# A change to a kernel

A Trainium2 kernel in raw Bass. Each change is traced through the code before it is run; then its result is given, and at the end why.

## The inputs

From the reference program:

~~~python
D_MODEL = 1024
BATCH = 1
SEQ = 256
DEPTH = 2
GRID_W = 64
CTX_LEN = 256
HEAD_DIM = 64
N_MOD = 6
NORM_EPS = 1e-6
ROPE_BASE = 10000.0
BLOCK = 128
HY_GROUPS = 4
HY_WIDTH = HY_GROUPS * HEAD_DIM
HY_ORDER = 2
HY_BANDS = 16
HY_EMB_DIM = 1 + 2 * HY_BANDS
HY_FILTER_WIDTH = 64
HY_SHORT_CONV = 3
HY_DECAY_MIN = 3.07
HY_DECAY_MAX = 15.35
WA_Q_HEADS = 8
WA_KV_HEADS = 2
WA_GROUP = WA_Q_HEADS // WA_KV_HEADS
WINDOW = 128
DA_HEADS = 4
DA_QK_DIM = 32
DA_V_DIM = 2 * DA_QK_DIM
DA_LAMBDA_BASE = 0.8
DA_LAMBDA_AMP = 0.6
DA_LAMBDA_RATE = 0.3
HY_COLS = (HY_ORDER + 1) * HY_WIDTH
WA_Q_COLS = WA_Q_HEADS * HEAD_DIM
WA_KV_COLS = WA_KV_HEADS * HEAD_DIM
WA_COLS = WA_Q_COLS + 2 * WA_KV_COLS
DA_QK_COLS = DA_HEADS * 2 * DA_QK_DIM
DA_COLS = 2 * DA_QK_COLS + DA_HEADS * DA_V_DIM
IN_COLS = HY_COLS + WA_COLS + DA_COLS
MIX_WIDTH = HY_WIDTH + WA_Q_COLS + DA_HEADS * DA_V_DIM
PEER_HEADS = 8
N_KEYS = 128
N_EXPERTS = N_KEYS * N_KEYS
PEER_TOPK = 16
PEER_QDIM = 256
~~~

The reference program's inputs, by name, type and shape:

~~~text
x: float32 [1, 256, 1024]
c: float32 [1, 1024]
ctx: float32 [1, 256, 1024]
c_ctx: float32 [1024]
w_mod: float32 [2, 1024, 6144]
b_mod: float32 [2, 6144]
norm1_g: float32 [2, 1024]
w_in: float32 [2, 1024, 2304]
hy_conv_w: float32 [2, 3, 768]
hy_conv_b: float32 [2, 768]
hy_w1: float32 [2, 33, 64]
hy_b1: float32 [2, 64]
hy_freq: float32 [2, 64]
hy_w2: float32 [2, 64, 64]
hy_b2: float32 [2, 64]
hy_w3: float32 [2, 64, 1024]
hy_decay: float32 [2, 2, 2, 256]
hy_bias: float32 [2, 2, 256]
wa_sink: float32 [2, 8]
da_lq1: float32 [2, 32]
da_lk1: float32 [2, 32]
da_lq2: float32 [2, 32]
da_lk2: float32 [2, 32]
da_norm_g: float32 [2, 64]
w_out: float32 [2, 1024, 1024]
norm2_g: float32 [2, 1024]
peer_wq: float32 [2, 1024, 2048]
peer_keys: float32 [2, 8, 2, 128, 128]
peer_u: float32 [2, 16384, 1024]
peer_v: float32 [2, 16384, 1024]
final_g: float32 [1024]
~~~

## The kernel

This version passes the check below. Parts that the changes do not touch are left out, as marked.

~~~python
import math
from contextlib import ExitStack
import concourse.bass as bass
import numpy as np
from concourse import mybir
F32 = mybir.dt.float32
U32 = mybir.dt.uint32
ALU = mybir.AluOpType
ACT = mybir.ActivationFunctionType
AX = mybir.AxisListType.X
P = 128
D = 1024
KD = D // P
SEQ = 256
LAYERS = 2
GRID_W = 64
EPS = 1e-6
HYW = 256
HY_COLS = 3 * HYW
FW = 64
EMB = 33
IN_COLS = 2304
WA0 = HY_COLS
DA0 = 1536
WA_HEADS, WA_KV = 8, 2
WA_SCALE = 64 ** -0.5
DA_HEADS = 4
DA_SCALE = 32 ** -0.5
HEADS = 8
TOPK = 16
NKEYS = 128
NEXP = NKEYS * NKEYS
NMOD_CHUNKS = 48
LOW = -3.0e38
BANKS = 6
AHEAD = 3
SLOTS = 4
SLOT_W = 3072
U_SLOTS, V_SLOTS, G_SLOTS = 8, 4, 4
C1 = 6.28125
C2 = 2.0 * math.pi - C1
ROUND = 12582912.0
PI_IN = 3.1415925
def lam_init_of(layer):
    return 0.8 - 0.6 * math.exp(-0.3 * layer)
def q_tiles(layer):
    return 4 if layer < LAYERS - 1 else 2
def streams(layer):
    return q_tiles(layer) // 2
LOADS = []
for _l in range(LAYERS):
    LOADS += [("mod", _l, n) for n in range(16)]
    LOADS += [("in", _l, n) for n in range(6)]
    LOADS += [("out", _l, n) for n in range(4)]
    LOADS += [("q", _l, n) for n in range(8)]
LOAD_AT = {key: n for n, key in enumerate(LOADS)}
def proj_units(layer):
    return [(c, t) for c in range(6) for t in range(4 if (layer < LAYERS - 1 or c >= 3) else 2)]
def attention_maps(layer):
    out = []
    for t in range(q_tiles(layer)):
        out += [("wa", t, h, 0) for h in range(WA_HEADS)]
        out += [("da", t, h, m) for h in range(DA_HEADS) for m in range(2)]
    return out
def stat_column(kind, t, h, m):
    return t * WA_HEADS + h if kind == "wa" else 32 + (t * DA_HEADS + h) * 2 + m
def has_pv(unit):
    return unit[0] == "wa" or unit[3] == 1
GROUPS = []
def _group(key, engine):
    GROUPS.append((key, engine))
def _plan():
    flip = ("dve", "act")
    for l in range(LAYERS):
        _group(("flt1", l), "dve")
        for n in range(16):
            _group(("mod", l, n), "dve")
            if n == 1:
                _group(("flt2", l), "dve")
            if n == 3:
                for tt in range(2):
# ... lines 82 to 100 left out
        def score(n):
            _group(("s", l, n), "dve" if maps[n][0] == "wa" and maps[n][1] < 2 else "act")
        for n in range(AHEAD):
            score(n)
# ... lines 105 to 111 left out
        for t in range(q_tiles(l)):
            for n in range(4):
                _group(("wo", l, n, t), "dve")
            if t > 0:
                for half in range(2):
                    _group(("h2T", l, t - 1, half), "act")
        for half in range(2):
            _group(("h2T", l, q_tiles(l) - 1, half), "act")
        for hp in range(2 * HEADS + 1):
            if hp < 2 * HEADS:
# ... lines 122 to 125 left out
GROUP_AT = {key: n for n, (key, _) in enumerate(GROUPS)}
FREED_COUNT = []
# ... lines 128 to 131 left out
LAST_USE = {}
# ... lines 133 to 141 left out
SQ_BEFORE = [l + sum(q_tiles(k) for k in range(l)) for l in range(LAYERS + 1)]
HEADS_BEFORE = [sum(HEADS * q_tiles(k) for k in range(l)) for l in range(LAYERS + 1)]
def build(nc, A, out):
    ctx = ExitStack()
    with ctx:
        def sb(name, shape, dt=F32):
            return ctx.enter_context(nc.sbuf_tensor("t_" + name, shape, dt))
        def sem(name):
            return ctx.enter_context(nc.semaphore(name))
# ... lines 151 to 155 left out
        ring = sb("ring", [P, SLOTS * SLOT_W])
        area_b = sb("area_b", [P, 6144])
        hT = area_h[:, :].rearrange("p (k t) -> p k t", k=KD)
        yre = area_h[:, 0:1024].rearrange("p (m n) -> p m n", m=2)
        yim = area_h[:, 1024:2048].rearrange("p (m n) -> p m n", m=2)
        z_buf = area_h[:, 2048:3072].rearrange("p (t s c) -> p t s c", t=2, s=2)
        hy_tmp = area_h[:, 3072:3584]
        hy_bias = area_h[:, 3584:4096].rearrange("p (o c) -> p o c", o=2)
        proj = area_p[:, :].rearrange("p (t c) -> p t c", t=4)
        junk = area_p[:, 0:D]
        scores = area_p[:, 0:4 * 2048]
        head_sc = area_p[:, 8192:8704].rearrange("p (b a k) -> p b a k", b=2, a=2)
        f_sum = area_a[:, 0:1024].rearrange("p (t n) -> p t n", t=2)
        f_dif = area_a[:, 1024:2048].rearrange("p (t n) -> p t n", t=2)
        f_win = area_a[:, 2048:3072]
        f_dec = area_a[:, 3072:4096]
        f_hw = area_a[:, 4096:4608]
        qkT = area_a[:, :].rearrange("p (b t) -> p b t", b=9)
        res_tmp = area_a[:, 0:256]
        qT = area_a[:, 0:1024].rearrange("p (b t) -> p b t", b=2)
        o_acc = area_a[:, 0:4096].rearrange("p (t n) -> p t n", t=4)
        diag = area_a[:, 4096:4608].rearrange("p (g n) -> p g n", g=G_SLOTS)
        w3_sb = area_y[0:FW, 0, :]
        f_arg = area_y[0:FW, 1, 0:256]
        f_rnd = area_y[0:FW, 1, 256:512]
        f_z1 = area_y[0:FW, 1, 512:768]
        f_z2 = area_y[0:FW, 1, 768:1024]
        conv_w = area_y[:, 0:3, :].rearrange("p a (b c) -> p (a b c)", b=1).rearrange("p (j c) -> p j c", j=4)
        u_prev = area_b[:, 0:3072].rearrange("p (t c) -> p t c", t=4)
        u_next = area_b[:, 3072:6144].rearrange("p (t c) -> p t c", t=4)
        p_buf = area_b[:, 0:2048].rearrange("p (n k) -> p n k", n=4)
        pT_buf = area_b[:, 2048:3072].rearrange("p (n k) -> p n k", n=2)
        rope_1 = area_a[:, 0:640]
        rope_2 = area_a[:, 640:1280]
        mod_rows = area_b[0:2, :]
        bmod_rows = area_p[0:2, 1024:7168]
        g2_rows = area_p[0:2, 7168:8192]
        da_sq = area_b[:, 4352:5376].rearrange("p (t c) -> p t c", t=4)
        gate_bc = area_b[:, 0:2048].rearrange("p (s n) -> p s n", s=2)
        a2_bc = area_b[:, 2048:4096].rearrange("p (s n) -> p s n", s=2)
        b2_bc = area_b[:, 4096:6144].rearrange("p (s n) -> p s n", s=2)
        keysT = area_b[:, 2048:4096].rearrange("p (h k) -> p h k", h=16)
        dot_junk = area_b[:, 4096:5120]
        cand = area_b[:, 5120:5376]
        cand2 = area_b[:, 5376:5632]
        onehot = area_b[:, 5632:5888]
        sc_left = area_b[:, 5888:6144].rearrange("p (a k) -> p a k", a=2)
        final_g = area_b[:, 2048:3072]
        y_flat = area_y[:, :, :].rearrange("p t n -> p (t n)")
        def wslot(key):
            s = LOAD_AT[key] % SLOTS
            return ring[:, s * SLOT_W:(s + 1) * SLOT_W]
        u_rows = [ring[:, n * D:(n + 1) * D] for n in range(U_SLOTS)]
        v_rows = [ring[:, (U_SLOTS + n) * D:(U_SLOTS + n + 1) * D] for n in range(V_SLOTS)]
        ident = sb("ident", [P, P])
        dft_c = sb("dft_c", [P, 2, 256])
        dft_s = sb("dft_s", [P, 2, 256])
        dft_i = sb("dft_i", [P, 2, 256])
        dft_cn = sb("dft_cn", [P, 2, P])
        dft_s0 = sb("dft_s0", [P, 2, P])
        cols = sb("cols", [P, 6])
        feat = sb("feat", [EMB, 256])
        rope = sb("rope", [P, 2, 192])
        mask = sb("mask", [P, 2, 512])
        iota16 = sb("iota16", [P, TOPK])
        c_raw = sb("c_raw", [P, KD * 2])
        c_tmp = sb("c_tmp", [P, KD * 2])
        c_act = sb("c_act", [P, KD, 2])
        g1 = sb("g1", [P, LAYERS, KD])
        sinks = sb("sinks", [P, LAYERS, WA_HEADS])
        nsinks = sb("nsinks", [P, LAYERS, WA_HEADS])
        lam_v = sb("lam_v", [P, 4, LAYERS * 32])
        lam_p = sb("lam_p", [P, 2, LAYERS * 32])
        lam_s = sb("lam_s", [P, 2, LAYERS])
        lam_n = sb("lam_n", [P, LAYERS])
        dag = sb("dag", [P, LAYERS, 64])
        fcol = sb("fcol", [FW, LAYERS, 3])
        w1_sb = sb("w1_sb", [EMB, LAYERS, FW])
        w2_sb = sb("w2_sb", [FW, LAYERS, FW])
        spec = sb("spec", [P, 5, 512])
        modc = sb("modc", [P, 2 * KD, 2])
        a1 = sb("a1", [P, KD, 2])
        ss = sb("ss", [P, 4])
        ms = sb("ms", [P, 4])
        rstd = sb("rstd", [P, 4])
# ... lines 241 to 262 left out
        gate = sb("gate", [P, 2, TOPK])
        idx_u = [sb(f"idx_u{b}", [P, TOPK], U32) for b in range(2)]
        idx_v = [sb(f"idx_v{b}", [P, TOPK], U32) for b in range(2)]
        dots = sb("dots", [P, 2, TOPK])
        gel = sb("gel", [P, 2, TOPK])
        wgt = sb("wgt", [P, 2, TOPK])
        bank = [ctx.enter_context(nc.psum_tensor(f"bank{b}", [P, 512], F32)) for b in range(8)]
        mod_scr = nc.dram_tensor("mod_scr", (LAYERS, 2, 6 * D), F32, kind="Internal").ap()
        u_scr = nc.dram_tensor("u_scr", (LAYERS, 2, SEQ + 2, HY_COLS), F32, kind="Internal").ap()
# ... lines 272 to 323 left out
        gate_exp = sem("gate_exp")
        idx_ready = sem("idx_ready")
        idxv_ready = sem("idxv_ready")
        u_in = [sem(f"u_in{n}") for n in range(U_SLOTS)]
        v_in = [sem(f"v_in{n}") for n in range(V_SLOTS)]
        dot_done = sem("dot_done")
        gelu_done = sem("gelu_done")
        w_ready = sem("w_ready")
        diag_ready = sem("diag_ready")
        v_used = sem("v_used")
        acc_done = sem("acc_done")
        gate_r = sem("gate_r")
        gate_done = sem("gate_done")
# ... lines 337 to 340 left out
        def wait_group(eng, key):
            eng.wait_ge(pe_group, GROUP_AT[key] + 1)
        def wait_taken(eng, key):
            n = GROUP_AT[key]
            eng.wait_ge(freed_sem[GROUPS[n][1]], FREED_COUNT[n])
        def stand_alone(eng):
            eng.nop(nofuse=True)
        def at(key):
            return bank[GROUP_AT[key] % BANKS]
        const_list = [
            (ident[:, :], A["k_ident"]), (dft_c[:, :, :], A["k_dft_c"]), (dft_s[:, :, :], A["k_dft_s"]),
# ... lines 352 to 365 left out
        CONSTS = 16 * len(const_list)
        block = ctx.enter_context(nc.Block())
        @block.sync
        def _(sp):
            for dst, src in const_list:
                sp.dma_start(dst, src).then_inc(consts_in, 16)
            sp.dma_start(u_scr[:, :, 0:SEQ + 2:SEQ + 1, :], A["k_zrows"]).then_inc(zrow_out, 16)
            def load_weights(kind, l, n):
                at_n = LOAD_AT[kind, l, n]
                if at_n >= SLOTS:
                    wait_group(sp, LAST_USE[LOADS[at_n - SLOTS]])
                if kind == "mod" and l > 0 and n == 0:
                    sp.wait_ge(dot_done, TOPK * HEADS_BEFORE[l])
                    sp.wait_ge(v_used, TOPK * HEADS_BEFORE[l])
                src, width = {"mod": (A["w_mod"], 384), "in": (A["w_in"], 384),
                              "out": (A["w_out"], 256), "q": (A["peer_wq"], 256)}[kind]
                dst = wslot((kind, l, n))[:, 0:KD * width].rearrange("p (k c) -> p k c", k=KD)
                sp.dma_start(dst, src[l].rearrange("(k p) c -> p k c", p=P)[:, :, n * width:(n + 1) * width]) \
                    .then_inc(w_in_slot[at_n % SLOTS], 16)
# ... lines 385 to 445 left out
        def _(pe):
            def open_group(key):
                n = GROUP_AT[key]
                if n >= BANKS:
                    pe.wait_ge(freed_sem[GROUPS[n - BANKS][1]], FREED_COUNT[n - BANKS])
                return bank[n % BANKS]
            def close(ins):
                ins.then_inc(pe_group, 1)
            def weights(kind, l, n, width):
                k = LOAD_AT[kind, l, n]
                pe.wait_ge(w_in_slot[k % SLOTS], 16 * (k // SLOTS + 1))
                return wslot((kind, l, n))[:, 0:KD * width].rearrange("p (k c) -> p k c", k=KD)
            def transposes(key, blocks):
                ps = open_group(key)
                for n, src in enumerate(blocks):
                    last = nc.tensor.transpose(ps[:, n * P:(n + 1) * P], src, ident[:, :])
                close(last)
            pe.wait_ge(consts_in, CONSTS)
            o_count = 0
            for l in range(LAYERS):
                T, S = q_tiles(l), streams(l)
# ... lines 467 to 469 left out
                for n in range(16):
# ... lines 471 to 480 left out
                    if n == 3:
                        pe.wait_ge(sin_done, 2 * l + 2)
                        pe.wait_ge(w3_in, 32 * (l + 1))
                        for tt in range(2):
                            for o in range(2):
                                ps = open_group(("flt3", l, tt, o))
                                close(nc.tensor.matmul(ps[:, :], f_z2[:, tt * P:(tt + 1) * P],
                                                       w3_sb[:, o * 512:(o + 1) * 512], start=True, stop=True))
                    if n == 8:
                        pe.wait_ge(fsum_ready, 4 * (l + 1))
                        for k in range(5):
# ... lines 492 to 495 left out
                            for tt in range(2):
                                last = nc.tensor.matmul(ps[:, :], mat[:, tt, :], rhs[:, tt, :],
                                                        start=tt == 0, stop=tt == 1)
                            close(last)
                wait_taken(pe, ("mod", l, 15))
                ps = open_group(("col", l))
                for k in range(2 * KD):
                    last = nc.tensor.transpose(ps[:, 2 * k:2 * k + 2], mod_rows[:, k * P:(k + 1) * P],
                                               ident[0:2, 0:2])
                close(last)
# ... lines 506 to 510 left out
                for c, t in proj_units(l):
                    w = weights("in", l, c, 384)
                    ps = open_group(("pj", l, c, t))
                    for kk in range(KD):
                        last = nc.tensor.matmul(ps[:, 0:384], hT[:, kk, t * P:(t + 1) * P], w[:, kk, :],
                                                start=kk == 0, stop=kk == KD - 1)
                    close(last)
# ... lines 518 to 535 left out
                for o in range(2):
                    if o == 1:
                        pe.wait_ge(z_ready, 2 * (l + 1))
                    for m in range(2):
                        for name, mat in (("re", dft_c), ("im", dft_s)):
                            ps = open_group((name, l, o, m))
                            for tt in range(2):
                                if o == 0:
                                    z = area_p[:, :].rearrange("p (s t c) -> p s t c", s=2, t=2)[:, 0:S, tt, 512:768]
                                else:
                                    z = z_buf[:, tt, 0:S, :]
                                last = nc.tensor.matmul(ps[:, 0:S * HYW], mat[:, tt, m * P:(m + 1) * P], z,
                                                        start=tt == 0, stop=tt == 1)
                            close(last)
                    pe.wait_ge(y_spec, 4 * l + 2 * o + 2)
                    for tt in range(2):
                        ps = open_group(("inv", l, o, tt))
                        for m in range(2):
                            for mat, y in ((dft_c, yre), (dft_i, yim)):
                                last = nc.tensor.matmul(ps[:, 0:S * HYW], mat[:, m, tt * P:(tt + 1) * P],
                                                        y[:, m, 0:S * HYW], start=(m == 0 and mat is dft_c),
                                                        stop=(m == 1 and mat is dft_i))
                        close(last)
                maps = attention_maps(l)
# ... lines 560 to 562 left out
                def score(n):
# ... lines 564 to 570 left out
                    else:
                        hm = 2 * h + m
                        r, b, kb = 32 * (hm % 4), 5 + hm // 4, 7 + hm // 4
                        rows = slice(r, r + 32)
                    close(nc.tensor.matmul(ps[:, 0:width], qkT[rows, b, t * P:(t + 1) * P], qkT[rows, kb, keys],
                                           start=True, stop=True))
                def transpose_probs(n, combs):
                    kind, t, h, m = maps[n]
                    if kind == "wa":
                        pe.wait_ge(exp_done, maps_before + n + 1)
                    else:
                        pe.wait_ge(comb_done, combs_before + combs)
                    transposes(("pt", l, n), [p_buf[:, n % 4, c * P:(c + 1) * P] for c in range(4 if t < 2 else 2)])
                def times_values(n, e):
# ... lines 585 to 587 left out
                    if h == 0:
                        o_count += 1
                        if o_count > 2:
                            pe.wait_ge(o_taken, o_count - 2)
                    ob = bank[6 + (o_count - 1) % 2]
                    col = WA0 + 640 + 64 * (h // 4) if kind == "wa" else DA0 + 512 + 64 * h
                    chunks = list(range(4)) if t < 2 else [2, 3]
                    for i, c in enumerate(chunks):
                        last = nc.tensor.matmul(ob[:, h * 64:(h + 1) * 64], pT_buf[:, e % 2, i * P:(i + 1) * P],
                                                proj[:, c, col:col + 64], start=i == 0, stop=i == len(chunks) - 1)
                    if h == (WA_HEADS if kind == "wa" else DA_HEADS) - 1:
# ... lines 599 to 617 left out
                for kk in range(KD - 2, KD):
                    wait_taken(pe, ("yT", l, kk))
                tiles_before = sum(q_tiles(k) for k in range(l))
                def transpose_h2(t):
                    pe.wait_ge(h2_ready, tiles_before + t + 1)
                    for half in range(2):
                        transposes(("h2T", l, t, half),
                                   [area_y[:, t, (half * 4 + j) * P:(half * 4 + j + 1) * P] for j in range(4)])
                for t in range(T):
                    for n in range(4):
                        w = weights("out", l, n, 256)
                        ps = open_group(("wo", l, n, t))
                        for kk in range(KD):
                            last = nc.tensor.matmul(ps[:, 0:256], hT[:, kk, t * P:(t + 1) * P], w[:, kk, :],
                                                    start=kk == 0, stop=kk == KD - 1)
                        close(last)
                    if t > 0:
                        transpose_h2(t - 1)
                transpose_h2(T - 1)
                wait_taken(pe, ("h2T", l, T - 1, 1))
                pe.wait_ge(keys_in, 16 * (l + 1))
                for hp in range(2 * HEADS + 1):
                    if hp < 2 * HEADS:
                        w = weights("q", l, hp // 2, 256)
                        c = (hp % 2) * P
                        ps = open_group(("q", l, hp))
                        for kk in range(KD):
                            last = nc.tensor.matmul(ps[:, 0:T * P], w[:, kk, c:c + P], hT[:, kk, 0:T * P],
                                                    start=kk == 0, stop=kk == KD - 1)
                        close(last)
                    if hp > 0:
                        wait_taken(pe, ("q", l, hp - 1))
                        ps = open_group(("sc", l, hp - 1))
                        for t in range(T):
                            last = nc.tensor.matmul(ps[:, t * P:(t + 1) * P],
                                                    qT[:, (hp - 1) % 2, t * P:(t + 1) * P], keysT[:, hp - 1, :],
                                                    start=True, stop=True)
                        close(last)
                base = HEADS_BEFORE[l]
                NH = HEADS * T
                def v_head(g, b, first):
                    if not first:
                        pe.wait_ge(acc_done, (g + (base - 1)) * 2)
                    for j in range(TOPK):
                        pe.wait_ge(v_in[j % V_SLOTS], (g + base) * 64 + 16 * (j // V_SLOTS) + 16)
                        pe.wait_ge(diag_ready, (g + base) * TOPK + j + 1)
                        for half in range(2):
                            last = nc.tensor.matmul(bank[2 * b + half][:, :], diag[:, j % G_SLOTS, :],
                                                    v_rows[j % V_SLOTS][:, half * 512:(half + 1) * 512],
                                                    start=j == 0, stop=j == TOPK - 1)
                        last.then_inc(v_used, 1)
                wait_taken(pe, ("sc", l, 2 * HEADS - 1))
                v_head(0, 0, True)
                v_head(1, 1, True)
                with pe.Fori(1, NH // 2 - 1) as i:
                    v_head(i * 2, 0, False)
                    v_head(i * 2 + 1, 1, False)
                v_head(NH - 2, 0, False)
                v_head(NH - 1, 1, False)
                pe.wait_ge(acc_done, 2 * (base + NH))
        @block.scalar
        def _(act):
            chained = [0]
            def chain(ins):
                chained[0] += 1
                ins.then_inc(act_c, 1)
                act.wait_ge(act_c, chained[0])
            def freed(ins):
                ins.then_inc(act_freed, 1)
            act.wait_ge(consts_in, CONSTS)
            nc.scalar.activation(c_tmp[:, :], c_raw[:, :], ACT.Exp, scale=-1.0).then_inc(c_exp, 1)
            act.wait_ge(lam_sum, 1)
            nc.scalar.activation(lam_s[:, :, :], lam_s[:, :, :], ACT.Exp).then_inc(lam_exp, 1)
            for l in range(LAYERS):
                T, S = q_tiles(l), streams(l)
                for n, z in enumerate((f_z1, f_z2)):
                    act.wait_ge(sin_arg, 2 * l + n + 1)
                    nc.scalar.activation(z, f_arg, ACT.Sin).then_inc(sin_done, 1)
                act.wait_ge(win_arg, l + 1)
                for tt in range(2):
                    if tt:
                        act.wait_ge(fsum_ready, 4 * l + 2)
                    nc.scalar.activation(f_win, f_dec, ACT.Exp, scale=cols[:, tt:tt + 1]).then_inc(win_done, 1)
                for n in range(5):
                    wait_group(act, ("spec", l, n))
                    scale = cols[:, 4:5] if n in (0, 2, 4) else cols[:, 5:6]
                    freed(nc.scalar.activation(spec[:, n, :], at(("spec", l, n))[:, :], ACT.Copy, scale=scale))
                if l > 0:
                    act.wait_ge(peer_done, l)
                for t in range(4):
                    ins = nc.scalar.activation(junk, x_res[:, t, :], ACT.Square, accum_out=ss[:, t:t + 1])
                    if t < 3:
                        chain(ins)
                ins.then_inc(sq_ready, 1)
                act.wait_ge(mod_ready, l + 1)
                for kk in range(1, KD, 2):
                    wait_group(act, ("hT", l, kk))
                    for s in range(2):
                        ins = nc.scalar.activation(hT[:, kk, s * 256:(s + 1) * 256],
                                                   at(("hT", l, kk))[:, s * 256:(s + 1) * 256], ACT.Identity,
                                                   bias=modc[:, kk, s:s + 1], scale=a1[:, kk, s:s + 1])
                    freed(ins)
                for c, t in proj_units(l):
                    if t % 2 == 1:
# ... lines 722 to 730 left out
                def exps(n):
# ... lines 732 to 734 left out
                    width = 512 if t < 2 else 256
                    masked = kind == "wa" and t < 2
                    src = p_buf[:, n % 4, 0:width] if masked else at(("s", l, n))[:, 0:width]
                    if not masked:
                        wait_group(act, ("s", l, n))
                    ins = nc.scalar.activation(p_buf[:, n % 4, 0:width], src, ACT.Exp, bias=nm[:, c:c + 1],
                                               scale=WA_SCALE if kind == "wa" else DA_SCALE,
                                               accum_out=lsum[:, c:c + 1])
                    ins.then_inc(exp_done, 1)
                    if not masked:
                        act.wait_ge(exp_done, maps_before + n + 1)
                        act.sem_inc(act_freed, 1)
# ... lines 747 to 764 left out
                def take_h2T(t):
                    for half in range(2):
                        key = ("h2T", l, t, half)
                        wait_group(act, key)
                        freed(nc.scalar.activation(hT[:, half * 4:half * 4 + 4, t * P:(t + 1) * P],
                                                   at(key)[:, :].rearrange("p (k c) -> p k c", k=4), ACT.Copy))
                tiles_before = sum(q_tiles(k) for k in range(l))
# ... lines 772 to 779 left out
                for hp in range(2 * HEADS):
# ... lines 781 to 783 left out
                    freed(nc.scalar.activation(qT[:, hp % 2, 0:T * P], at(("q", l, hp))[:, 0:T * P], ACT.Copy))
                base = HEADS_BEFORE[l]
                NH = HEADS * T
                def copy_scores(g, b):
                    act.wait_ge(idx_ready, g + (base - 1))
                    nc.scalar.activation(head_sc[:, b, :, :].rearrange("p a k -> p (a k)"),
                                         scores[:, bass.ds(g * 256, 256)], ACT.Copy).then_inc(sc_in, 1)
                def gate_exps(g):
                    act.wait_ge(best_ready, g + (base + 1))
                    nc.scalar.activation(ebest[:, :], best_s[:, :], ACT.Exp, bias=nbest[:, 0:1],
                                         accum_out=esumb[:, 0:1]).then_inc(gate_exp, 1)
                def gelu(g, b):
                    act.wait_ge(dot_done, (g + base) * TOPK + TOPK)
                    nc.scalar.activation(gel[:, b, :], dots[:, b, :], ACT.Gelu).then_inc(gelu_done, 1)
                def diagonals(g, b, js, first=False):
                    act.wait_ge(w_ready, g + (base + 1))
                    for j in js:
                        if not (first and base == 0 and j < G_SLOTS):
                            act.wait_ge(v_used, (g + base) * TOPK + j - G_SLOTS + 1)
                        nc.scalar.activation(diag[:, j % G_SLOTS, :], ident[:, :], ACT.Copy,
                                             scale=wgt[:, b, j:j + 1]).then_inc(diag_ready, 1)
                def step(g, b, first=False, last=False):
                    if not last:
                        copy_scores(g + 1, 1 - b)
                    diagonals(g - 1, 1 - b, range(TOPK // 2), first)
                    if not last:
                        gate_exps(g + 1)
                    diagonals(g - 1, 1 - b, range(TOPK // 2, TOPK))
                    gelu(g, b)
# ... lines 813 to 827 left out
                gelu(0, 0)
                step(1, 1, first=True)
                with act.Fori(1, NH // 2 - 1) as i:
                    step(i * 2, 0)
                    step(i * 2 + 1, 1)
                step(NH - 2, 0)
                step(NH - 1, 1, last=True)
                diagonals(NH - 1, 1, range(TOPK))
            act.wait_ge(peer_done, LAYERS)
            for t in range(2):
                ins = nc.scalar.activation(junk, x_res[:, t, :], ACT.Square, accum_out=ss[:, t:t + 1])
                if t == 0:
                    chain(ins)
            ins.then_inc(sq_ready, 1)
        @block.gpsimd
        def _(pool):
            nc.gpsimd.memset(mhalf[:, :], -0.5).then_inc(pool_c, 1)
            pool.wait_ge(pool_c, 1)
            norms = [0]
            def power(dst, src, count):
                norms[0] += 1
                pool.wait_ge(ms_ready, norms[0])
                nc.gpsimd.tensor_tensor(dst, src, mhalf[:, 0:count], ALU.pow).then_inc(rstd_ready, 1)
            for l in range(LAYERS):
                T = q_tiles(l)
# ... lines 853 to 864 left out
                NH = HEADS * T
                wait_group(pool, ("sc", l, 2 * HEADS - 1))
                def gather_u(g, b, j, first=False):
                    if not (first and j < U_SLOTS):
                        pool.wait_ge(dot_done, (g + base) * TOPK + j - U_SLOTS + 1)
                    stand_alone(pool)
                    pool.indirect_dma_start(u_rows[j % U_SLOTS], None, A["peer_u"],
                                            bass.IndirectOffsetOnAxis(idx_u[b][:, j:j + 1], 0)) \
                        .then_inc(u_in[j % U_SLOTS], 16)
                def gather_v(g, b, j, first=False):
                    if not (first and j < V_SLOTS):
                        pool.wait_ge(v_used, (g + base) * TOPK + j - V_SLOTS + 1)
                    stand_alone(pool)
                    pool.indirect_dma_start(v_rows[j % V_SLOTS], None, A["peer_v"],
                                            bass.IndirectOffsetOnAxis(idx_v[b][:, j:j + 1], 0)) \
                        .then_inc(v_in[j % V_SLOTS], 16)
                def step(g, b, first=False):
                    pool.wait_ge(idx_ready, g + (base + 1))
                    pool.wait_ge(idxv_ready, g + base)
                    for j in range(TOPK):
                        gather_u(g, b, j)
                        gather_v(g - 1, 1 - b, j, first)
                pool.wait_ge(idx_ready, base + 1)
                for j in range(TOPK):
                    gather_u(0, 0, j, True)
                step(1, 1, True)
                with pool.Fori(1, NH // 2) as i:
                    step(i * 2, 0)
                    step(i * 2 + 1, 1)
                pool.wait_ge(idxv_ready, base + NH)
                for j in range(TOPK):
                    gather_v(NH - 1, 1, j)
            power(rstd[:, 0:2], ms[:, 0:2], 2)
        @block.vector
        def _(dve):
            V = nc.vector
            counts = {}
            def done(ins, signal=dve_c):
                counts[signal.name] = counts.get(signal.name, 0) + 1
                ins.then_inc(signal, 1)
                dve.wait_ge(signal, counts[signal.name])
            def freed(ins):
                done(ins, dve_freed)
            dve.wait_ge(consts_in, CONSTS)
# ... lines 909 to 926 left out
            def mean_square(tiles):
                nonlocal sq_count
                sq_count += 1
                dve.wait_ge(sq_ready, sq_count)
                done(V.tensor_scalar(ms[:, tiles], ss[:, tiles], 1.0 / D, EPS, ALU.mult, ALU.add), ms_ready)
            def await_power():
                nonlocal rstd_count
                rstd_count += 1
                dve.wait_ge(rstd_ready, rstd_count)
            for l in range(LAYERS):
                T, S = q_tiles(l), streams(l)
                dve.wait_ge(w3_in, 32 * (l + 1))
                done(V.scalar_tensor_tensor(f_dec, f_dec, -1.0, f_dec, ALU.mult, ALU.max), win_arg)
                def sine_argument(n):
                    key = ("flt1", l) if n == 0 else ("flt2", l)
                    wait_group(dve, key)
                    if n:
                        dve.wait_ge(sin_done, 2 * l + 1)
                    freed(V.tensor_scalar(f_arg, at(key)[0:FW, 0:256], fcol[:, l, 1 + n:2 + n], fcol[:, l, 0:1],
                                          ALU.add, ALU.mult))
                    done(V.tensor_scalar(f_rnd, f_arg, 1.0 / (2.0 * math.pi), ROUND, ALU.mult, ALU.add))
                    done(V.tensor_scalar(f_rnd, f_rnd, -ROUND, None, ALU.add))
                    done(V.scalar_tensor_tensor(f_arg, f_rnd, -C1, f_arg, ALU.mult, ALU.add))
                    done(V.scalar_tensor_tensor(f_arg, f_rnd, -C2, f_arg, ALU.mult, ALU.add))
                    done(V.tensor_scalar(f_arg, f_arg, PI_IN, -PI_IN, ALU.min, ALU.max), sin_arg)
# ... lines 952 to 1002 left out
                    def tap(j):
                        return conv_w[:, j:j + 1, :].to_broadcast([P, T, HY_COLS])
# ... lines 1005 to 1040 left out
                W = S * HYW
                def sv(ap):
                    return ap[:, 0:W].rearrange("p (s c) -> p s c", c=HYW)
                for o in range(2):
# ... lines 1045 to 1055 left out
                    for tt in range(2):
# ... lines 1057 to 1062 left out
                        freed(V.tensor_tensor(hy_tmp[:, 0:W], hy_tmp[:, 0:W], at(key)[:, 0:W], ALU.add))
                        dst = z_buf[:, tt, 0:S, :] if o == 0 else \
                            area_y[:, :, :].rearrange("p (s t) c -> p s t c", s=2)[:, 0:S, tt, 0:HYW]
                        done(V.tensor_tensor(dst, sv(hy_tmp), pj[:, 0:S, tt, o * HYW:(o + 1) * HYW], ALU.mult),
                             z_ready if o == 0 else dve_c)
                maps = attention_maps(l)
                maps_before = sum(len(attention_maps(k)) for k in range(l))
                def stats(n):
# ... lines 1071 to 1074 left out
                    width = 512 if t < 2 else 256
                    if kind == "wa" and t < 2:
                        freed(V.tensor_tensor_reduce(out=p_buf[:, n % 4, :], in0=at(key)[:, :], in1=mask[:, t, :],
                                                     scale=1.0, scalar=LOW, op0=ALU.add, op1=ALU.max,
# ... lines 1079 to 1086 left out
                def combine(n):
                    kind, t, h, m = maps[n]
                    c = stat_column(*maps[n])
                    width = 512 if t < 2 else 256
                    dve.wait_ge(exp_done, maps_before + n + 1)
                    done(V.reciprocal(rr[:, :], lsum[:, c - 1:c + 1]))
                    done(V.tensor_tensor(rr[:, 1:2], rr[:, 1:2], lam_n[:, l:l + 1], ALU.mult))
                    p0, p1 = p_buf[:, (n - 1) % 4, 0:width], p_buf[:, n % 4, 0:width]
                    done(V.tensor_scalar(p1, p1, rr[:, 1:2], None, ALU.mult))
                    done(V.scalar_tensor_tensor(p1, p0, rr[:, 0:1], p1, ALU.mult, ALU.add), comb_done)
                def take_outputs(n):
                    nonlocal o_count
                    kind, t, h, m = maps[n]
                    o_count += 1
                    dve.wait_ge(pv_done, o_count)
                    width, c = (512, 256) if kind == "wa" else (256, 768)
                    done(V.tensor_copy(area_y[:, t, c:c + width], bank[6 + (o_count - 1) % 2][:, 0:width]), o_taken)
                for n in range(AHEAD):
                    stats(n)
                finished = None
                e = 0
                for n, unit in enumerate(maps):
                    if unit[0] == "da" and has_pv(unit):
                        combine(n)
                    if n + AHEAD < len(maps):
                        stats(n + AHEAD)
                    if has_pv(unit):
# ... lines 1114 to 1117 left out
                        e += 1
                        if finished is not None:
                            take_outputs(finished)
                            finished = None
# ... lines 1122 to 1150 left out
                def modulated_norm(t):
                    await_power()
                    done(V.scalar_tensor_tensor(area_y[:, t, :], x_res[:, t, :], rstd[:, t:t + 1],
                                                a2_bc[:, t // 2, :], ALU.mult, ALU.mult))
                    done(V.tensor_tensor(area_y[:, t, :], area_y[:, t, :], b2_bc[:, t // 2, :], ALU.add), h2_ready)
# ... lines 1156 to 1170 left out
                done(V.memset(o_acc[:, 0:T, :], 0.0))
                base = HEADS_BEFORE[l]
                NH = HEADS * T
                CH = 27
                chain0 = counts.get(dve_c.name, 0)
                def top_k(g, b):
                    k = [0]
                    def link(ins):
                        k[0] += 1
                        ins.then_inc(dve_c, 1)
                        dve.wait_ge(dve_c, g * CH + (chain0 + k[0]))
                        if k[0] in (1, 2, 3, 4, 5, 6, 7, 8, 9, 12, 13, 14, 15, 16):
                            stand_alone(dve)
                    dve.wait_ge(sc_in, g + (base + 1))
                    stand_alone(dve)
                    for a in range(2):
                        src = head_sc[:, b, a, :]
                        link(V.max(top_s[:, a, 0:8], src))
                        link(V.max_index(top_i[:, a, 0:8], top_s[:, a, 0:8], src))
                        link(V.match_replace(sc_left[:, a, :], top_s[:, a, 0:8], src, LOW))
                        link(V.max(top_s[:, a, 8:16], sc_left[:, a, :]))
                        link(V.max_index(top_i[:, a, 8:16], top_s[:, a, 8:16], sc_left[:, a, :]))
                    link(V.tensor_copy(top_f[:, :, :], top_i[:, :, :]))
                    c3 = cand.rearrange("p (a b) -> p a b", a=TOPK)
                    link(V.tensor_tensor(c3, top_s[:, 0, :].unsqueeze(2).to_broadcast([P, TOPK, TOPK]),
                                         top_s[:, 1, :].unsqueeze(1).to_broadcast([P, TOPK, TOPK]), ALU.add))
                    link(V.max(best_s[:, 0:8], cand))
                    link(V.match_replace(cand2, best_s[:, 0:8], cand, LOW))
                    link(V.max(best_s[:, 8:16], cand2))
                    ins = V.tensor_scalar(nbest[:, :], best_s[:, 0:1], -1.0, None, ALU.mult)
                    ins.then_inc(best_ready, 1)
                    link(V.max_index(best_j[:, 0:8], best_s[:, 0:8], cand))
                    link(V.max_index(best_j[:, 8:16], best_s[:, 8:16], cand2))
                    link(V.tensor_scalar(part_u[:, 0, :], best_j[:, :], 4, None, ALU.logical_shift_right))
                    link(V.tensor_scalar(part_u[:, 1, :], best_j[:, :], 15, None, ALU.bitwise_and))
                    link(V.tensor_copy(part_f[:, :, :], part_u[:, :, :]))
                    oh = onehot.rearrange("p (s r) -> p s r", s=TOPK)
                    for a in range(2):
                        link(V.tensor_tensor(oh, part_f[:, a, :].unsqueeze(2).to_broadcast([P, TOPK, TOPK]),
                                             iota16[:, :].unsqueeze(1).to_broadcast([P, TOPK, TOPK]), ALU.is_equal))
                        link(V.tensor_tensor(oh, oh, top_f[:, a, :].unsqueeze(1).to_broadcast([P, TOPK, TOPK]),
                                             ALU.mult))
                        link(V.tensor_reduce(pick[:, a, :], oh, AX, ALU.add))
                    link(V.tensor_scalar(pick[:, 0, :], pick[:, 0, :], float(NKEYS), float(l * NEXP),
                                         ALU.mult, ALU.add))
                    assert k[0] == CH
                    V.tensor_tensor(idx_u[b][:, :], pick[:, 0, :], pick[:, 1, :], ALU.add).then_inc(idx_ready, 1)
                    dve.wait_ge(gate_exp, g + (base + 1))
                    V.reciprocal(rbest[:, :], esumb[:, :]).then_inc(gate_r, 1)
                    dve.wait_ge(gate_r, g + (base + 1))
                    V.tensor_scalar(gate[:, b, :], ebest[:, :], rbest[:, 0:1], None, ALU.mult).then_inc(gate_done, 1)
                def weights_of(g, b):
                    dve.wait_ge(gelu_done, g + (base + 1))
                    dve.wait_ge(gate_done, g + (base + 1))
                    V.tensor_tensor(wgt[:, b, :], gel[:, b, :], gate[:, b, :], ALU.mult).then_inc(w_ready, 1)
                def accumulate(g, b):
                    dve.wait_ge(v_used, (g + base) * TOPK + TOPK)
                    tile = g // HEADS
                    for half in range(2):
                        dst = area_a[:, bass.ds(tile * D + half * 512, 512)]
                        ins = V.tensor_tensor(dst, dst, bank[2 * b + half][:, :], ALU.add)
                        ins.then_inc(acc_done, 1)
                    dve.wait_ge(acc_done, (g + (base + 1)) * 2)
                def dot(g, b, j):
                    dve.wait_ge(u_in[j % U_SLOTS], (g + base) * 32 + 16 * (j // U_SLOTS) + 16)
                    tile = g // HEADS
                    V.scalar_tensor_tensor(out=dot_junk, in0=u_rows[j % U_SLOTS], scalar=1.0,
                                           in1=y_flat[:, bass.ds(tile * D, D)], op0=ALU.mult, op1=ALU.mult,
                                           accum_out=dots[:, b, j:j + 1]).then_inc(dot_done, 1)
                    dve.wait_ge(dot_done, (g + base) * TOPK + j + 1)
                def step(g, b, first=False, second=False, last=False):
                    if not first:
                        weights_of(g - 1, 1 - b)
                        if not second:
                            accumulate(g - 2, b)
                    dve.wait_ge(idx_ready, g + (base + 1))
                    V.tensor_copy(idx_v[b][:, :], idx_u[b][:, :]).then_inc(idxv_ready, 1)
                    for j in range(TOPK // 2):
                        dot(g, b, j)
                    if not last:
                        top_k(g + 1, 1 - b)
                    for j in range(TOPK // 2, TOPK):
                        dot(g, b, j)
                top_k(0, 0)
                step(0, 0, first=True)
                step(1, 1, second=True)
                with dve.Fori(1, NH // 2 - 1) as i:
                    step(i * 2, 0)
                    step(i * 2 + 1, 1)
                step(NH - 2, 0)
                step(NH - 1, 1, last=True)
                weights_of(NH - 1, 1)
                accumulate(NH - 2, 0)
                accumulate(NH - 1, 1)
                counts[dve_c.name] = chain0 + NH * CH
                dve.wait_ge(gate5_in, 16 * sum(streams(k) for k in range(l + 1)))
                for t in range(T):
                    done(V.tensor_tensor(o_acc[:, t, :], o_acc[:, t, :], gate_bc[:, t // 2, :], ALU.mult))
                    done(V.tensor_tensor(x_res[:, t, :], x_res[:, t, :], o_acc[:, t, :], ALU.add),
                         peer_done if t == T - 1 else dve_c)
            mean_square(slice(0, 2))
            await_power()
            dve.wait_ge(fg_in, 16)
            for t in range(2):
                done(V.scalar_tensor_tensor(area_y[:, t, :], x_res[:, t, :], rstd[:, t:t + 1], final_g,
                                            ALU.mult, ALU.mult), out_ready)
def _tables():
    n = 2 * SEQ
    t = np.arange(SEQ)
    ang = 2.0 * np.pi * ((t[:, None] * t[None, :]) % n) / n
    cos, sin = np.cos(ang), -np.sin(ang)
    sin[:, 0] = 0.0
    alt = np.where(t % 2 == 0, 1.0, -1.0)
    cos_alt, sin_alt = cos.copy(), sin.copy()
    cos_alt[:, 0] = alt
    sin_alt[:, 0] = alt
    def tiles(a):
        return a.reshape(2, P, -1).transpose(1, 0, 2)
    f = np.float32
    tl = np.linspace(0.0, 1.0, SEQ, dtype=f)
    bands = np.linspace(1e-4, 15, 16, dtype=f)
    phase = (f(2.0 * math.pi / SEQ) * np.arange(SEQ, dtype=f)[:, None] * bands).astype(f)
# ... lines 1293 to 1316 left out
def _lay_out(i):
    L = LAYERS
    def by_part(a):
        a = a.reshape(a.shape[:-1] + (-1, P))
        return np.moveaxis(a, -1, 0)
# ... lines 1322 to 1339 left out
def kernel(**inputs):
    import concourse.bacc as bacc
    from concourse.bass_utils import run_bass_kernel_spmd
    nc = bacc.Bacc("TRN2", target_bir_lowering=False, num_devices=1)
    arrays = {n: np.asarray(a) for n, a in inputs.items()}
    arrays = {n: np.ascontiguousarray(a) for n, a in _lay_out(arrays).items()}
    arrays.update({n: np.ascontiguousarray(a, dtype=np.float32) for n, a in _tables().items()})
    aps = {n: nc.dram_tensor(n, a.shape, F32, kind="ExternalInput").ap() for n, a in arrays.items()}
    out = nc.dram_tensor("out", (1, SEQ, D), F32, kind="ExternalOutput").ap()
    build(nc, aps, out)
    r = run_bass_kernel_spmd(nc, [arrays], core_ids=[0])
    return r.results[0]["out"]
~~~

## The check

Each version is built for the chip and then run in the instruction-level simulator with its race detector on. The run must end, and the outputs must be finite and agree with the reference within bounds. A version can fail by a data race, a semaphore race, a deadlock, NaN or inf, wrong values, a read of memory that it has not written, or a refusal by the build. The simulator fills memory that was never written with NaN and refuses most reads of bytes that still belong to an earlier tile.

## Change 1, to the kernel above

~~~diff
--- before.py
+++ after.py
@@ -36,7 +36,7 @@
 AHEAD = 3
 SLOTS = 4
 SLOT_W = 3072
-U_SLOTS, V_SLOTS, G_SLOTS = 8, 4, 4
+U_SLOTS, V_SLOTS, G_SLOTS = 4, 4, 4
 C1 = 6.28125
 C2 = 2.0 * math.pi - C1
 ROUND = 12582912.0
@@ -195,7 +195,7 @@
         a2_bc = area_b[:, 2048:4096].rearrange("p (s n) -> p s n", s=2)
         b2_bc = area_b[:, 4096:6144].rearrange("p (s n) -> p s n", s=2)
         keysT = area_b[:, 2048:4096].rearrange("p (h k) -> p h k", h=16)
-        dot_junk = area_b[:, 4096:5120]
+        dot_junk = area_b[:, 4096:4608].bitcast(mybir.dt.bfloat16)
         cand = area_b[:, 5120:5376]
         cand2 = area_b[:, 5376:5632]
         onehot = area_b[:, 5632:5888]
@@ -657,18 +657,18 @@
                 NH = HEADS * T
                 def v_head(g, b, first):
                     if not first:
-                        pe.wait_ge(acc_done, (g + (base - 1)) * 2)
+                        pe.wait_ge(acc_done, (g + base) * 2)
                     for j in range(TOPK):
-                        pe.wait_ge(v_in[j % V_SLOTS], (g + base) * 64 + 16 * (j // V_SLOTS) + 16)
+                        pe.wait_ge(v_in[j % V_SLOTS], (g + base) * (16 * TOPK // V_SLOTS) + 16 * (j // V_SLOTS) + 16)
                         pe.wait_ge(diag_ready, (g + base) * TOPK + j + 1)
                         for half in range(2):
-                            last = nc.tensor.matmul(bank[2 * b + half][:, :], diag[:, j % G_SLOTS, :],
+                            last = nc.tensor.matmul(bank[half][:, :], diag[:, j % G_SLOTS, :],
                                                     v_rows[j % V_SLOTS][:, half * 512:(half + 1) * 512],
                                                     start=j == 0, stop=j == TOPK - 1)
                         last.then_inc(v_used, 1)
                 wait_taken(pe, ("sc", l, 2 * HEADS - 1))
                 v_head(0, 0, True)
-                v_head(1, 1, True)
+                v_head(1, 1, False)
                 with pe.Fori(1, NH // 2 - 1) as i:
                     v_head(i * 2, 0, False)
                     v_head(i * 2 + 1, 1, False)
@@ -1228,11 +1228,11 @@
                     tile = g // HEADS
                     for half in range(2):
                         dst = area_a[:, bass.ds(tile * D + half * 512, 512)]
-                        ins = V.tensor_tensor(dst, dst, bank[2 * b + half][:, :], ALU.add)
+                        ins = V.tensor_tensor(dst, dst, bank[half][:, :], ALU.add)
                         ins.then_inc(acc_done, 1)
                     dve.wait_ge(acc_done, (g + (base + 1)) * 2)
                 def dot(g, b, j):
-                    dve.wait_ge(u_in[j % U_SLOTS], (g + base) * 32 + 16 * (j // U_SLOTS) + 16)
+                    dve.wait_ge(u_in[j % U_SLOTS], (g + base) * (16 * TOPK // U_SLOTS) + 16 * (j // U_SLOTS) + 16)
                     tile = g // HEADS
                     V.scalar_tensor_tensor(out=dot_junk, in0=u_rows[j % U_SLOTS], scalar=1.0,
                                            in1=y_flat[:, bass.ds(tile * D, D)], op0=ALU.mult, op1=ALU.mult,
@@ -1241,12 +1241,13 @@
                 def step(g, b, first=False, second=False, last=False):
                     if not first:
                         weights_of(g - 1, 1 - b)
-                        if not second:
-                            accumulate(g - 2, b)
-                    dve.wait_ge(idx_ready, g + (base + 1))
-                    V.tensor_copy(idx_v[b][:, :], idx_u[b][:, :]).then_inc(idxv_ready, 1)
                     for j in range(TOPK // 2):
                         dot(g, b, j)
+                        if j == 1 and not first and not second:
+                            accumulate(g - 2, b)
+                        if j == 1:
+                            dve.wait_ge(idx_ready, g + (base + 1))
+                            V.tensor_copy(idx_v[b][:, :], idx_u[b][:, :]).then_inc(idxv_ready, 1)
                     if not last:
                         top_k(g + 1, 1 - b)
                     for j in range(TOPK // 2, TOPK):
~~~

### Trace

1. The diff, hunk by hunk.
 - U_SLOTS 8→4: `u_rows` covers ring columns 0:4096, `v_rows` moves to 4096:8192, and `u_in` shrinks to four semaphores.
 - `dot_junk` becomes a bf16 view of `area_b[:, 4096:4608]`.
 - `v_head`: the `acc_done` threshold rises by one head, the `v_in` threshold becomes a formula, `bank[2 * b + half]` becomes `bank[half]`, and head 1 now waits.
 - `accumulate`: reads `bank[half]`.
 - `dot`: the `u_in` threshold becomes a formula.
 - DVE `step`: `accumulate(g - 2, b)`, the `idx_ready` wait and the `idx_v` copy move after dot j=1.

2. U slot counts. Each slot receives 16/4 = 4 gathers per head, worth 64. The threshold is `(g + base) * (16 * TOPK // U_SLOTS) + 16 * (j // U_SLOTS) + 16`. With g=0, base=0: j=0 gives 16, j=4 gives 32, j=15 gives 64. Head 1, j=0 gives 80. In layer 1, base = 8*4 = 32, so the first threshold is 32*64+16 = 2064, right after 32 heads of 64. The last head of layer 1 (g=15) ends at 47*64+64 = 3072. The `v_in` formula gives 64 per head, the old constant.

3. Can two gathers on one `u_in` be in flight together? `gather_u` waits `dot_done >= (g + base) * TOPK + j - U_SLOTS + 1`. For j=4 of head g that is 16(g+base)+1, so dot 0 has completed and had waited for the slot's whole earlier increment. For j=0 it is 16(g+base)-3, meaning dot 12 of the previous head, which used slot 0. The unguarded first four gathers of a layer follow `wait_group(pool, ("sc", l, 2 * HEADS - 1))`, far behind the preceding layer's dots. The Trainium skill's DMA page warns about several in-flight DMAs sharing a semaphore; here one is in flight per semaphore.

4. Ring space. `v_rows[3]` ends at column 8192, inside 4*3072 = 12288. The q weights' last matmuls precede the close of `("sc", l, 15)`, on which the pool waits. The next layer's loads wait for `dot_done` and `v_used` at 16*HEADS_BEFORE[l], and later loads follow on the same SP stream. The new placement remains within the region those waits protect.

5. `dot_junk`. 512 fp32 columns are 2048 bytes, which are 1024 bf16 elements, matching `u_rows` and the D-wide slice of `y_flat`. It ends at 4608, clear of `cand` at 5120 and `keysT` ending at 4096. The destination is SBUF, so PSUM's 4-byte write rule does not apply, and 4096*4 is aligned. No printed line reads it. The useful result goes to `accum_out=dots`, an fp32 tile. Does bf16 output spoil the sum? The Trainium skill's VectorE page gives fp32 internal compute; whether the accumulator sees rounded products is not said. Even rounded, products carry at most about 2^-9 relative error each, averaged over 1024 terms. A builder objection would most naturally concern a bf16 accumulator, and this one is fp32. A small uncertainty remains.

6. Single-buffered PSUM. Heads g and g+1 now share banks 0 and 1. PE waits `acc_done >= (g + base) * 2` before head g. Only the two adds of each `accumulate` increment it, so all heads through g-1 have been read. For g=1, base=0 it is 2, head 0's adds. For g=2 it is 4. `accumulate` itself waits `v_used >= (g + base) * TOPK + TOPK`, attached to the second half's matmul; the PSUM page states that matmuls complete in program order, so the first half is complete too. Each bank has a single accumulation group opened by `start=j == 0`. Head 0 starts after `wait_taken` of the last sc group, as before, and a layer ends with PE waiting for 2*(base+NH). Bank conflict closed.

7. Does the shared bank create a cycle? Take step(2) in layer 0.
 - DVE: `weights_of(1, 1)` needs gelu(1), which follows ACT's diagonals of head 0. Diagonal 15 needs `v_used` 12, and head 0 has no `acc_done` wait.
 - Pool step(2): gather_u(2,0) needs dot_done 29; gather_v(1,0) needs v_used 13; gather_u(2,1) needs dot_done 30. All precede head 1's matmuls, so dots 0 and 1 run.
 - DVE then waits v_used 16, met by head 0, and adds. acc_done reaches 2 and head 1 starts.
 - Pool: gather_v(1,3) needs v_used 16; gather_u(2,4) needs dot_done 33, already met; gather_v(1,4) needs v_used 17, met by head 1's j=0.

8. Same trip, later. Dot 7 needs gather_u(2,7), behind gather_v(1,6), which needs v_used 19. PE reaches that with diagonals 0..2, issued by ACT after `w_ready` 2. `copy_scores(3)` precedes those and waits idx_ready 2, already signalled. `top_k(3)` needs gate_exps(3), after diagonals up to 7, which need v_used 20; gather_v(1,3) was issued earlier. Second half: gather_u(2,15) needs dot_done 44, which dot 11 gives. No cycle.

9. First and last trips. The pool prologue stops at j=4 until dot(0,0,0); DVE needs only gathers already issued, and `top_k(1)` follows eight dots. step(1) skips the accumulation because head 0 is unfinished. In step(NH-1), head NH-3 is added after dot 1, releasing head NH-2. The tail adds NH-2, which releases NH-1, whose V gathers come after the pool's `idxv_ready >= base + NH` wait; head NH-1 is then added. ACT's final diagonals only wait on `w_ready` and `v_used`. Part of ACT's prologue is left out but unchanged.

10. The moved `idx_v` copy. Pool step(g+1) waits `idxv_ready` g+1+base, so the value exists before gather_v(g). Could the copy overwrite indices still read for head g-2? The copy remains after `accumulate(g - 2, b)`, whose v_used wait implies every V gather of g-2 landed. `idx_u[b]` is rewritten only by `top_k(g + 2)`, one step later.

11. Dots now precede the accumulation. They write `dots[b]`, last read by gelu(g-2); `weights_of(g - 1, 1 - b)` still stands first and waits a later gelu count. They touch neither `o_acc` nor the banks. `dot` waits its own `dot_done`, so junk rewrites are ordered.

12. Weighing: no definite fault found. The riskiest access is head g+1's write into banks 0 and 1 while head g may be unread; `pe.wait_ge(acc_done, (g + base) * 2)` closes it, and placing the accumulation after only two dots lets the four-slot gathers progress. The residual risk is the builder's treatment of the bf16 junk output. The forecast is a pass.

Verdict before the run: it passes the check (chance of passing: 88 in 100).

### Result

The version passed the check.

## Why change 1 passed

A near version failed with a data race:

~~~text
RaceCondition: Single-core race (core 0)
WRITE(t_idx_v0) without proper synchronization with prior op READ(t_idx_v0) that updates v_in3 to 64, but this WRITE only waited on v_in3 >= 48.
Prior Instruction I-5853 :  PL DMACopy out=[dt.float32@t_ring_set+7168:[[12288, 128], [1, 1024]]] in=[dt.float32@peer_v_set:[[1024, 32768], [1, 1024]], dt.uint32@t_idx_v0_set+15:[[16, 128], [1, 1]], R[Pool_last_index_5851]] queue=qPoolDynamic mode=Copy oob_is_err=True cce_op=AluOpType.bypass single_packet=False ant_dge_precooked=False  update:S[v_in3]+=16
[cut]
~~~

From that version to this one:

~~~diff
--- before.py
+++ after.py
@@ -1242,10 +1242,11 @@
                     if not first:
                         weights_of(g - 1, 1 - b)
-                    dve.wait_ge(idx_ready, g + (base + 1))
-                    V.tensor_copy(idx_v[b][:, :], idx_u[b][:, :]).then_inc(idxv_ready, 1)
                     for j in range(TOPK // 2):
                         dot(g, b, j)
                         if j == 1 and not first and not second:
                             accumulate(g - 2, b)
+                        if j == 1:
+                            dve.wait_ge(idx_ready, g + (base + 1))
+                            V.tensor_copy(idx_v[b][:, :], idx_u[b][:, :]).then_inc(idxv_ready, 1)
                     if not last:
                         top_k(g + 1, 1 - b)
~~~

The easiest break is the moved `idx_v` copy. `gather_v(g - 2, b, j)` reads `idx_v[b]`, and step g rewrites it. The line that keeps this right is `dve.wait_ge(v_used, (g + base) * TOPK + TOPK)` in `accumulate(g - 2, b)`, issued before `V.tensor_copy(idx_v[b][:, :], idx_u[b][:, :])`. For head 0 it waits for `v_used` 16. PE increments for j=15 only after `v_in[3]` reaches 64, so every gather's index read is over.

The near version copies before dot 0. The strongest earlier order through `v_used` is `weights_of(1, 1)`: gelu(1) follows ACT's diagonal 15 of head 0, which waits only for `v_used` 12. That covers j=11, where `v_in[3]` is 48. The message states just this: the write of `t_idx_v0` waited on `v_in3 >= 48`, while the read through column 15 raises `v_in3` to 64. The kernel before the change had the same protection, with `accumulate` ahead of the copy.

The deciding rule, an index tile must not be rewritten before its last gather completes, is stated by the message; the counts come from the code. The shared banks are likewise kept by `pe.wait_ge(acc_done, (g + base) * 2)`. Behaviour on a chip: not run.

The trace in hindsight. The forecast was right. Step 10 decided it: it asked whether the copy could overwrite indices still read for head g-2, and closed that with the `v_used` wait in `accumulate`, the order the near version lacks. Step 12 ranked the bank reuse as riskier, and step 6 closed that too. One figure is false: step 5 bounds the bf16 rounding error of a product at about 2^-9, but bf16 keeps eight significant bits, so rounding to nearest can err by about 2^-8; the forecast did not turn on it. The recounts agree: 3072, 29, 13, 33, 19, 20 and 44. The pass settles for the simulator the doubt in step 5 about the bf16 `dot_junk`, in both the build and the values; step 5 rested on a guess there. Step 9 leaned partly on left-out ACT lines.

To carry over. When a copy that refills a gather's index tile is moved, find the wait that covers the last gather of the head that used that buffer before, and check that the copy still follows it; a wait that covers only earlier gathers, here 48 of 64, is not enough.
